# A change to a kernel

A Trainium2 kernel in raw Bass. Each change is traced through the code before it is run; then its result is given, and at the end why.

## The inputs

From the reference program:

~~~python
D_MODEL = 1024
BATCH = 1
SEQ = 512
DEPTH = 2
N_MIXERS = 2
MIX_WIDTH = D_MODEL
X_WIDTH = D_MODEL // 4
N_X_HEADS = 4
X_HEAD_DIM = X_WIDTH // N_X_HEADS
SEQ_MIX_WIDTH = MIX_WIDTH - X_WIDTH
LIN_HEAD_DIM = 128
N_LIN_HEADS = SEQ_MIX_WIDTH // LIN_HEAD_DIM
CONV_WIDTH = 4
CHUNK = 64
SB_HEAD_DIM = 64
N_SB_HEADS = SEQ_MIX_WIDTH // SB_HEAD_DIM
SB_BLOCK = 128
N_MEM = 256
D_FF = 4 * D_MODEL
EPS = 1e-6
N_A_LAYERS = (DEPTH + 1) // 2
N_B_LAYERS = DEPTH // 2
IN_A = 4 * SEQ_MIX_WIDTH + 2 * N_LIN_HEADS + X_WIDTH
IN_B = 3 * SEQ_MIX_WIDTH + X_WIDTH
DEPTH_2 = 1
MEM_LEN = 256
POOL_WIDTH = D_MODEL // 2
POOL_WINDOWS = (2, 4, 8, 16)
POOL_GROUPS = len(POOL_WINDOWS)
POOL_GROUP_WIDTH = POOL_WIDTH // POOL_GROUPS
DIFF_HEADS = 4
DIFF_HEAD_DIM = 64
DIFF_V_DIM = 2 * DIFF_HEAD_DIM
Q_WIDTH = DIFF_HEADS * 2 * DIFF_HEAD_DIM
ATTN_WIDTH = DIFF_HEADS * DIFF_V_DIM
MIX_WIDTH_2 = POOL_WIDTH + ATTN_WIDTH
Q_BLOCK = 128
ROPE_THETA = 10000.0
CROSS_HEADS = 4
NORM_EPS = 1e-6
def setup_inputs(seed=0):
    out = dict(first_inputs(seed))
    for name, value in second_inputs(seed + 1).items():
        if name != "x":
            out[name + "_2"] = value
    return out
def setup_inputs(seed=0):
    import zlib
    import numpy as np
    out = dict(_drawn_inputs(seed))
    spreads = {}
    factors = {'mem_norm': 3.485,
     'dt_bias_a': 8.0,
     'g_mix_2': 8.0,
     'pool_scale_2': 8.0,
     'lambda_q1_2': 8.0,
     'lambda_k1_2': 8.0,
     'lambda_q2_2': 4.113,
     'lambda_k2_2': 8.0,
     'g_subln_2': 34.511,
     'g_cross_2': 8.0,
     'g_mem_2': 8.0,
     'g_mlp_2': 16.411,
     'g_final_2': 8.03}
    for name, (base, spread) in spreads.items():
        noise = np.random.default_rng([zlib.crc32(name.encode()), seed]).standard_normal(out[name].shape)
        drawn = base * np.exp(spread * noise) if base else spread * noise
        out[name] = jnp.asarray(drawn.astype(out[name].dtype))
    for name, factor in factors.items():
        out[name] = (out[name] * factor).astype(out[name].dtype)
    return out
~~~

## The kernel

This version passes the check below. Parts that the changes do not touch are left out, as marked.

~~~python
import numpy as np
import concourse.bass as bass
from concourse import mybir
from contextlib import ExitStack
F32 = mybir.dt.float32
F32R = mybir.dt.float32r
ALU = mybir.AluOpType
ACT = mybir.ActivationFunctionType
AX = mybir.AxisListType
P = 128
S = 512
D = 1024
KD = D // P
NB = S // P
MEM = 256
MB = MEM // P
W = 768
NT = W // P
H_LIN = 6
UC = 256
# ... lines 21 to 31 left out
U0, NU, KIND = {}, {}, []
for _name, _n, _kind in PHASES:
    U0[_name], NU[_name] = len(KIND), _n
# ... lines 35 to 56 left out
NCON = _at
SB_OFF = [0, 512, 1024, 896]
SB_WID = [512, 384, 256, 128]
SB_ALL = 1280
# ... lines 61 to 74 left out
def program(nc, ws, xt_in, memt_in, memt2_in, par_in, con_in, rope_in, rcnt_in, out):
    ctx = ExitStack()
    with ctx:
        def sb(name, shape, dt=F32, scope=ctx, align=32):
            return scope.enter_context(nc.sbuf_tensor(name, shape, dt, align_bytes=align))
        sems = {}
# ... lines 81 to 84 left out
        RSC = sb("RSC", [P, NB])
        EPST = sb("EPST", [P, 1])
        ONE1 = sb("ONE1", [P, 1])
        WARM = sb("WARM", [P, 1])
        MST = sb("MST", [P, 2, 4, NB])
# ... lines 90 to 95 left out
        XT = sb("XT", [P, KD, S])
# ... lines 97 to 99 left out
        Y = sb("Y", [P, KD, S])
# ... lines 101 to 108 left out
        PS = ctx.enter_context(nc.psum_tensor("PS", [P, 8, 512], F32))
        PSF = PS[:, :, :].rearrange("p b n -> p (b n)")
        def con(name, width=P):
            return CON[:, CCOL[name]:CCOL[name] + width]
# ... lines 113 to 126 left out
            CX = sb("CX", [P, 2, S], scope=sc)
            BGT = sb("BGT", [12, S], scope=sc)
            SMALL = sb("SMALL", [P, 8, 24], scope=sc)
            RQK = sb("RQK", [P, 2 * NT, NB], scope=sc)
# ... lines 131 to 141 left out
        with ExitStack() as sc:
            QKB = sb("QKB", [P, 2 * NT, S], scope=sc)
            QB, KB = QKB[:, 0:NT, :], QKB[:, NT:2 * NT, :]
            MO = sb("MO", [P, 2, S], scope=sc)
            VB = sb("VB", [P, NT, NB, P], scope=sc)
            MQB = sb("MQB", [P, 2, S], scope=sc)
            TAIL = sb("TAIL", [P, 2, 640], scope=sc)
            ABUF = sb("ABUF", [P, SB_ALL], scope=sc)
        with ExitStack() as sc:
# ... lines 151 to 156 left out
            LAM = sb("LAM", [P, 8], scope=sc)
            PA = sb("PA", [P, 2, 16 + S], scope=sc)
            DST = sb("DST", [P, 5, 4 * NB], scope=sc)
            DMX = sb("DMX", [P, 2, 2, NB], scope=sc)
# ... lines 161 to 164 left out
        with ExitStack() as sc:
            CQ = sb("CQ", [P, KD, S], scope=sc)
            CQ_END = sb("CQ_END", [P, 4, S], scope=sc)
            CK = sb("CK", [P, KD, MEM], scope=sc)
            CV = sb("CV", [P, MB, D], scope=sc)
# ... lines 170 to 177 stand in the diff
        AW = [ABUF[:, :], YF[:, 2 * SB_ALL:3 * SB_ALL]]
        DP0 = [YF[:, SB_ALL * e:SB_ALL * (e + 1)] for e in range(2)]
        DP1 = YF[:, 2 * SB_ALL:3 * SB_ALL]
# ... lines 181 to 212 left out
        def emptied(kind, u, j, i=None, step=0):
            return lin(EMPTIED[kind][u] + j + 1, 2 * step, i)
# ... lines 215 to 228 left out
        def mlp_tiles(L):
# ... lines 230 to 238 stand in the diff
        def diagonals(ap):
            return ap.rearrange("p (i x n) -> p x i n", i=2, x=5)[:, 3:5, :, :]
        def sb_at(h, i):
            return (5 * h + i, 3 + h, 8 + h)[max(i - 2, 0)] * P
        block = ctx.enter_context(nc.Block())
        @block.sync
        def _(sp):
            for k in range(0, KD, 2):
                sp.dma_start(STG[0][:, k:k + 2, :].rearrange("p k n -> p (k n)"),
                             ws[0, :, k * UC:(k + 2) * UC]).then_inc(sems[f"first{k // 2}"], 16)
# ... lines 249 to 306 left out
            pool.wait_ge(sems["emptied_dve"], emptied("dve", U0["B.mlp"] + 31, 1))
# ... lines 308 to 311 left out
            pool.wait_ge(sems["ma_out"], 16)
# ... lines 313 to 318 left out
        def _(pe):
            I_ = con("ident")
            def mm(o, l, r, start, stop, **kw):
                return pe.matmul(o, l, r, start=start, stop=stop, **kw)
# ... lines 323 to 343 left out
            def wait_bank(u, j, i=None, step=0):
                if u >= 2:
                    kind = KIND[u - 2]
                    pe.wait_ge(sems[f"emptied_{kind}"], emptied(kind, u - 2, j, i, step))
# ... lines 348 to 395 left out
            def memory_rows(u, xh, xl, split=None):
                s = u % 2
                if u == 0:
                    for k in range(KD):
# ... lines 400 to 404 left out
                        for t in range(MB):
                            bank = early_bank(0, t)
# ... lines 407 to 415 left out
                for t in range(MB):
                    if not early:
                        wait_bank(u, t)
                    bank = early_bank(u, t) if early else PS[:, 2 * s + t, 0:UC]
                    xs = slice(t * P, (t + 1) * P)
                    for k in range(KD):
                        if split is not None and t == 0:
                            pe.wait_ge(sems["hl"], split_done(split, k))
                        mm(bank, xh[:, k, xs], WH[s][:, k, :], k == 0, False)
                        mm(bank, xl[:, k, xs], WH[s][:, k, :], False, False)
                        last = mm(bank, xh[:, k, xs], WL[s][:, k, :], False, k == KD - 1)
                    last.then_inc(sems["tile"], 1)
            def value_rows(u, beside):
# ... lines 429 to 437 stand in the diff
                        mm(bank, HL[:, k, xs], WH[s][:, k, :], False, False)
                        last = mm(bank, HH[:, k, xs], WL[s][:, k, :], False, k == KD - 1)
                        if t % 2 and k == KD - 1:
# ... lines 441 to 447 stand in the diff
                        pe.wait_ge(sems["ma_exp"], 2 * (8 * a + i))
                    else:
                        ready()
                    for b in range(2):
                        last = mm(PS[:, sbank, b * MEM:(b + 1) * MEM], blk(q(h), 2 * half + b), k(h), True, True)
                    last.then_inc(sems["ma_s"], 1)
                def turn(i):
                    pe.wait_ge(sems["ma_p"], 8 * a + i + 1)
                    if i:
                        pe.wait_ge(sems["ma_out"], 8 * a + i)
# ... lines 458 to 462 left out
                def weigh(i):
                    h = i // 2
                    pe.wait_ge(sems["ma_pt"], 8 * a + i + 1)
# ... lines 466 to 480 left out
                def scores(h):
                    e = h % 2
                    if h >= 2:
                        pe.wait_ge(sems["ma_exp"], 4 * (8 + h - 1))
                    for b in range(NB):
                        for c in range(chunks):
                            last = mm(PSF[:, (4 * e) * 512 + b * MEM:(4 * e) * 512 + (b + 1) * MEM], blk(q(h, c), b), k(h, c),
                                      c == 0, c == chunks - 1)
                    last.then_inc(sems["ma_s"], 1)
                def turn(h):
                    e = h % 2
                    pe.wait_ge(sems["ma_p"], 16 + h + 1)
                    if h >= 2:
                        pe.wait_ge(sems["ma_out"], 16 + h - 1)
# ... lines 495 to 501 left out
                    pe.wait_ge(sems["ma_pt"], 16 + h + 1)
# ... lines 503 to 520 left out
                        pe.wait_ge(sems["emptied_dve"], emptied("dve", U0[name] + r, j))
# ... lines 522 to 549 left out
            def delta_net():
                def per(n, k, e, g):
                    return lin(2 * (k - 1) + e + 1, 2 * n, g)
                with pe.Fori(0, H_LIN // 2) as g:
# ... lines 554 to 627 left out
                    for e in range(2):
                        pe.wait_ge(sems["ors"], per(1, 1, e, g))
                        for b in range(NB):
                            last = mm(PS[:, 4 * e, b * P:(b + 1) * P], ORT[e][:, 1, b:b + 1].to_broadcast([P, P]), I_, True, True)
# ... lines 632 to 672 stand in the diff
                                  skip_group_check=True)
                    last.then_inc(sems["sb_rc"], 1)
                def apply(n):
                    e, g, c = n % 2, n // 2, n % 2
                    pe.wait_ge(sems["sb_cap"], n + 1)
                    if c == 0 and g >= 2:
                        pe.wait_ge(sems["hl"], split_done("B.mix", g))
                    for i, (t, j) in enumerate(SB_BLOCKS[c]):
                        for h in range(2):
# ... lines 682 to 695 stand in the diff
                if t:
                    pe.wait_ge(sems["rope_sin"], t)
                x = (QC if t < 4 else KC)[:, t % 4, :]
                mm(PS[:, 7, :], con("swap"), x, True, True).then_inc(sems["rope_mm"], 1)
# ... lines 700 to 713 left out
            def layer_c_mixer():
                def scores(h, c):
                    pe.wait_ge(sems["df_exp"], 8 * (h - 1) + 4 * c + 4)
                    for b in (3, 2, 0, 1):
                        o = 1536 * c + DF_OFF[b]
                        last = mm(PSF[:, o:o + DF_WID[b]], QC[64 * c:64 * c + 64, h, b * P:(b + 1) * P],
                                  KC[64 * c:64 * c + 64, h, 0:DF_WID[b]], True, True)
                    last.then_inc(sems["df_s"], 1)
# ... lines 722 to 740 left out
                pe.wait_ge(sems["emptied_dve"], emptied("dve", U0["C.gate"] + 3, 1))
# ... lines 742 to 783 left out
                pe.wait_ge(sems["emptied_act"], emptied("act", U0["AB"[L] + ".mem"], 1))
# ... lines 785 to 805 left out
                    last.then_inc(sems["l2ss"], 1)
                if n == 0:
                    pe.wait_ge(sems["emptied_dve"], emptied("dve", U0["A.bg"], 1))
# ... lines 809 to 818 left out
                                     lambda: pe.wait_ge(sems["emptied_dve"], emptied("dve", U0["A.memq"], 1)))
            for r in range(NU["A.gate"]):
                product(U0["A.gate"] + r, None, 0, HH, HL, between=lambda: beside_gate(2 * r),
                        beside=lambda n: memory_a(16 * r + n))
                beside_gate(2 * r + 1)
            pe.wait_ge(sems["emptied_dve"], emptied("dve", U0["A.gate"] + 2, 1))
# ... lines 825 to 829 left out
            projection("B.qk", split="B.in", norm="B.in")
            projection("B.memq")
            memory_b = memory_beside(1, lambda h: MQB[(h % 2) * 64:(h % 2) * 64 + 64, h // 2, :],
# ... lines 833 to 840 stand in the diff
            mlp(1)
            finish_post("B.post2")
            projection("C.u", split="C.in", norm="C.in")
            projection("C.qk")
# ... lines 845 to 855 left out
                    pe.wait_ge(sems["emptied_act"], emptied("act", U0["C.mem"] + 2 * pr + 1, 1))
# ... lines 857 to 866 left out
            pe.wait_ge(sems["emptied_dve"], emptied("dve", U0["C.cq"] + 3, 1))
# ... lines 868 to 873 left out
        def _(act):
            def A(o, i, f, **kw):
                return act.activation(o, i, f, **kw)
            def split_hi(u, i=None, step=0):
                s = u % 2
                act.wait_ge(sems[f"load{s}"], lin(16 * (u // 2 + s), 8 * step, i))
                if u >= 2:
                    act.wait_ge(sems["tile"], lin(2 * u - 2, 2 * step, i))
                A(WH[s][:, :, :], STG[s][:, :, :], ACT.Copy).then_inc(sems["hi"], 1)
# ... lines 883 to 902 left out
            def units(name, norm=None, evac=None, behind=None, post=None):
                def fn(u, i, step):
                    first = u == U0[name] and i is None
                    if norm and first:
                        root(norm)
                        if u + 2 < UNITS:
                            split_hi(u + 2)
                        factor(norm)
                    if evac:
                        for j in range(2):
                            evac(u, i, step, j)
                    if post and u == U0[name] + NU[name] - 1:
                        root(post)
                    if not (norm and first) and u + 2 < UNITS:
                        split_hi(u + 2, i, step)
                    if behind:
                        behind(u - U0[name])
                run_phase(act, name, fn)
# ... lines 921 to 927 left out
                    A(dst(t), PS[:, 2 * (u % 2) + t, 0:UC], ACT.Copy, scale=RSC[:, t:t + 1]).then_inc(sems["emptied_act"], 1)
# ... lines 929 to 936 left out
                    act.wait_ge(sems["emptied_dve"], emptied("dve", u, j, i, step))
# ... lines 938 to 958 left out
                        act.wait_ge(sems["emptied_dve"], emptied("dve", ub + 28 + r, k % 2))
# ... lines 960 to 965 left out
            def out_tile(name, sums):
                def evac(u, i, step, j):
                    k = 2 * (u - U0[name]) + j
                    act.wait_ge(sems["tile"], 2 * u + j + 1)
                    bank = PS[:, 2 * (u % 2) + j, :]
                    square(sums, k, bank)
                    A(Y[:, k, :], bank, ACT.Copy).then_inc(sems["emptied_act"], 1)
                return evac
# ... lines 974 to 980 stand in the diff
                for b in range(2):
                    A(HALF[e][:, b * MEM:(b + 1) * MEM], PS[:, sbank, b * MEM:(b + 1) * MEM], ACT.Exp, scale=64 ** -0.5,
                      bias=MST[:, e, 1, b:b + 1], accum_out=MST[:, e, 2, b:b + 1]).then_inc(sems["ma_exp"], 1)
            def half_turned(a, i):
# ... lines 985 to 1001 stand in the diff
                    act.wait_ge(sems["ma_nm"], 16 + h + 1)
                    if h >= 2:
                        act.wait_ge(sems["ma_tr"], 16 + h - 1)
                    for b in range(NB):
                        A(PROB[e][:, b * MEM:(b + 1) * MEM], PSF[:, 2048 * e + b * MEM:2048 * e + (b + 1) * MEM], ACT.Exp,
                          scale=scale, bias=MST[:, e, 1, b:b + 1], accum_out=MST[:, e, 2, b:b + 1]).then_inc(sems["ma_exp"], 1)
# ... lines 1008 to 1012 left out
                    A(PROBT[e], PSF[:, 2048 * e + 1024:2048 * e + 2048], ACT.Copy).then_inc(sems["ma_pt"], 1)
# ... lines 1014 to 1018 left out
                    last.then_inc(sems["ma_out"], 1)
# ... lines 1020 to 1028 left out
            def mix_hi(q, k, src):
                A(HH[:, k, :], src, ACT.Copy).then_inc(sems["hh"], 1)
            def delta_net():
                def per(n, k, e, g):
                    return lin(2 * (k - 1) + e + 1, 2 * n, g)
                with act.Fori(0, H_LIN // 2) as g:
# ... lines 1035 to 1043 left out
                    for lv in range(1, 7):
                        for e in range(2):
# ... lines 1046 to 1048 left out
                            A(YT[e], PS[:, 4 * e + 1, :], ACT.Copy).then_inc(sems["lv_yc"], 1)
# ... lines 1050 to 1052 left out
                    for e in range(2):
                        act.wait_ge(sems["ow"], per(1, 1, e, g))
                        A(ORT[e][:, 0, :], ORT[e][:, 0, :], ACT.Sqrt, scale=1.0 / P)\
                            .then_inc(sems["ort"], 1)
                    for e in range(2):
                        act.wait_ge(sems["obc"], per(1, 1, e, g))
# ... lines 1059 to 1087 stand in the diff
                A(HH[:, g, :], PS[:, SB_OUT[g % 2], :], ACT.Copy).then_inc(sems["hh"], 1)
            def values(name, dst):
                def fn(r):
                    for j in range(2):
                        t = 2 * r + j
                        act.wait_ge(sems["vtr"], VIDX[name] + t + 1)
                        A(dst[:, t, :, :].rearrange("p b n -> p (b n)"), PS[:, 5 + t % 2, :], ACT.Copy).then_inc(sems["vrow"], 1)
# ... lines 1095 to 1130 left out
                      scale=RSC[:, t:t + 1]).then_inc(sems["emptied_act"], 1)
# ... lines 1132 to 1152 left out
                act.wait_ge(sems["emptied_dve"], emptied("dve", u, j, i, step))
# ... lines 1154 to 1166 left out
            def square_qk(t):
                if t >= 4:
                    act.wait_ge(sems["l2ss"], t - 3)
                elif t == 0:
                    act.wait_ge(sems["ss"], 2)
                act.wait_ge(sems["silu"], t + 1)
                A(SQ[:, t % 4, :], QKV[:, t, :], ACT.Square).then_inc(sems["l2sq"], 1)
            def decays_1():
                act.wait_ge(sems["bg"], 1)
                A(sm[1], par("a_log", 0, 24), ACT.Exp).then_inc(sems["sc_act"], 1)
                A(sm[5], BG[:, 0:6, :].rearrange("p h b -> p (h b)"), ACT.Exp, scale=-1.0).then_inc(sems["sc_act"], 1)
                act.wait_ge(sems["sc_dve"], 2)
                A(sm[2], sm[2], ACT.Exp, scale=-1.0).then_inc(sems["sc_act"], 1)
                act.wait_ge(sems["sc_act"], 3)
                A(sm[2], sm[2], ACT.Ln, bias=ONE1[:, 0:1]).then_inc(sems["sc_act"], 1)
            def decays_2():
                act.wait_ge(sems["gc_mm"], 1)
                gc = PS[:, 5, 64:88].rearrange("p (h b) -> p h b", b=NB)
                gl = PS[:, 5, 96:120].rearrange("p (h b) -> p h b", b=NB)
                A(SC[:, :, 4, :], gc, ACT.Copy).then_inc(sems["sc_act"], 1)
                A(sm[7], PS[:, 5, 64:88], ACT.Exp).then_inc(sems["sc_act"], 1)
# ... lines 1188 to 1216 stand in the diff
                A(GATES[:, t, :], TMP[t // 3][t % 3][:, :], ACT.Silu).then_inc(sems["gate_silu"], 1)
            act.wait_ge(sems["gate_silu"], NT)
            delta_net()
            for k in range(KD):
                if k < NT:
                    act.wait_ge(sems["gated"], k + 1)
                elif k == NT:
                    act.wait_ge(sems["ma_out"], 8)
# ... lines 1225 to 1230 left out
            units("B.qk", norm="B.in")
            units("B.memq")
            def value_tiles(r, j):
                u = U0["B.v"] + r
# ... lines 1235 to 1258 stand in the diff
            operand("B.mlp", "B.mlp", XT, "pre_mlp1", lambda k: x_new("B.post", k), used=U0["B.mlp"])
            mlp(1)
            operand("C.in", "C.in", XT, "g_mix", lambda k: x_new("B.post2", k), used=U0["C.u"])
            units("C.u", norm="C.in")
            units("C.qk")
            value_units("C.v", VC)
            def gate_sig(u, i, step, j):
                k = 2 * (u - U0["C.gate"]) + j
                act.wait_ge(sems["emptied_dve"], emptied("dve", u, j))
# ... lines 1268 to 1319 left out
                            lambda k: act.wait_ge(sems["emptied_dve"], emptied("dve", U0["C.out"] + k // 2, k % 2)),
# ... lines 1321 to 1329 left out
            act.wait_ge(sems["ma_out"], 20)
# ... lines 1331 to 1339 left out
        def _(dve):
# ... lines 1341 to 1344 left out
            def split_lo(u, i=None, step=0):
                s = u % 2
                dve.wait_ge(sems["hi"], lin(u + 1, step, i))
                tt(WL[s][:, :, :], STG[s][:, :, :], WH[s][:, :, :].bitcast(F32), ALU.subtract).then_inc(sems["lo"], 1)
# ... lines 1349 to 1356 left out
            def units(name, norm=None, evac=None, behind=None, post=False):
                def fn(u, i, step):
                    first = u == U0[name] and i is None
                    if norm and first:
                        invert(norm)
                        split_lo(u + 2)
                        dve.wait_ge(sems["rs"], copies_done(norm))
                    if evac:
                        for j in range(2):
                            dve.wait_ge(sems["tile"], lin(2 * u + j + 1, 2 * step, i))
                            evac(u, i, step, j)
                    if not (norm and first) and u + 2 < UNITS and not (post and u == U0[name] + NU[name] - 1):
                        split_lo(u + 2, i, step)
                    if behind:
                        behind(u - U0[name])
                run_phase(dve, name, fn)
# ... lines 1373 to 1376 left out
                    tt(o, PS[:, 2 * (u % 2) + j, :], RS[:, :], ALU.mult).then_inc(sems["emptied_dve"], 1)
# ... lines 1378 to 1381 left out
                    tt(dst[:, k, :], dst[:, k, :], PS[:, 2 * (u % 2) + j, :], ALU.add).then_inc(sems["emptied_dve"], 1)
# ... lines 1383 to 1392 left out
                    stt(RR[:, t % 2, :], bank, 0.0, RS[:, :], ALU.max, ALU.mult).then_inc(sems["emptied_dve"], 1)
                    dve.wait_ge(sems["emptied_dve"], emptied("dve", u, j, i, step))
# ... lines 1395 to 1400 left out
                    tt(dst[:, t, :], dst[:, t, :], PS[:, 2 * (u % 2) + j, :], ALU.add).then_inc(sems["emptied_dve"], 1)
# ... lines 1402 to 1426 left out
            def post_and_operand(post, gain, q, gain_in, u_next):
# ... lines 1428 to 1430 left out
                    dve.wait_ge(sems["emptied_act"], emptied("act", U0[post[0] + ".out"] + 3, 1))
# ... lines 1432 to 1443 left out
                split_lo(u_next)
# ... lines 1445 to 1451 stand in the diff
            def half_normalise(a, i):
                e, n = i % 2, 8 * a + i
                dve.wait_ge(sems["ma_exp"], 2 * n + 2)
                dve.reciprocal(MST[:, e, 3, 0:2], MST[:, e, 2, 0:2]).then_inc(sems["ma_ri"], 1)
                dve.wait_ge(sems["ma_ri"], n + 1)
                p = HALF[e].rearrange("p (b m) -> p b m", b=2)
                tt(p, p, MST[:, e, 3, 0:2].unsqueeze(2).to_broadcast([P, 2, MEM]), ALU.mult).then_inc(sems["ma_p"], 1)
            def memory_half(a, i):
                half_normalise(a, i)
                if i + 1 < 8:
                    half_top(a, i + 1)
# ... lines 1463 to 1474 left out
                    dve.wait_ge(sems["ma_exp"], 4 * n - 28)
                    dve.reciprocal(MST[:, e, 3, :], MST[:, e, 2, :]).then_inc(sems["ma_ri"], 1)
                    dve.wait_ge(sems["ma_ri"], n + 1)
                    p = PROB[e].rearrange("p (b m) -> p b m", b=NB)
                    tt(p, p, MST[:, e, 3, :].unsqueeze(2).to_broadcast([P, NB, MEM]), ALU.mult).then_inc(sems["ma_p"], 1)
# ... lines 1480 to 1485 left out
            def mix_lo(q, n, src, k=None):
                k = n if k is None else k
                dve.wait_ge(sems["hh"], split_done(q, n))
                tt(HL[:, k, :], src, HH[:, k, :].bitcast(F32), ALU.subtract).then_inc(sems["hl"], 1)
# ... lines 1490 to 1574 left out
            def stick_breaking():
                def softplus(n):
                    e, c = n % 2, n % 2
                    dve.wait_ge(sems["sb_l"], n + 1)
# ... lines 1579 to 1588 left out
                        tt(tail[:, :, 0, :], five[:, :, 1, :], tail[:, :, 1, :], ALU.add).then_inc(sems["sb_t"], 1)
# ... lines 1590 to 1605 stand in the diff
                    t = 2 * (u - U0[name]) + j
                    if t >= 2:
                        dve.wait_ge(sems["vtr"], VIDX[name] + t - 1)
                    tt(Y[:, t % 2, :], PS[:, 2 * (u % 2) + j, :], RS[:, :], ALU.mult).then_inc(sems["emptied_dve"], 1)
# ... lines 1610 to 1635 left out
                tt(CONV_IN[j][:, 3:3 + S], PS[:, 2 * (u % 2) + j, :], RS[:, :], ALU.mult).then_inc(sems["emptied_dve"], 1)
# ... lines 1637 to 1652 left out
                    tt(BGT[:, :], PS[0:12, 2 * (u % 2), :], RS[0:12, :], ALU.mult).then_inc(sems["emptied_dve"], 2)
# ... lines 1654 to 1661 left out
            def decays_1():
                dve.wait_ge(sems["bg_tr"], 1)
                dve.tensor_copy(BG[:, :, :], PS[:, 5, 0:48].rearrange("p (b h) -> p h b", b=NB)).then_inc(sems["bg"], 1)
                dve.wait_ge(sems["bg"], 1)
                sc(tt(sm[0], BG[:, 6:12, :].rearrange("p h b -> p (h b)"), par("dt", 0, 24), ALU.add))
                sc(stt(sm[2], sm[0], -1.0, sm[0], ALU.mult, ALU.max))
                dve.wait_ge(sems["sc_act"], 4)
                sc(stt(sm[3], sm[0], 0.0, sm[2], ALU.max, ALU.add))
                sc(stt(SC[:, :, 0, :], hb(sm[3]), -1.0, hb(sm[1]), ALU.mult, ALU.mult))
                sc(dve.tensor_scalar(sm[5], sm[5], 1.0, None, ALU.add))
                sc(dve.reciprocal(SC[:, :, 1, :], hb(sm[5])))
            def decays_2():
                dve.wait_ge(sems["sc_act"], 7)
                sc(tt(hb(sm[0]), hb(PS[:, 5, 96:120]), SC[:, :, 4, :], ALU.subtract))
                sc(tt(SC[:, :, 5, :], SC[:, :, 1, :], hb(sm[7]), ALU.mult))
                dve.wait_ge(sems["l2rt"], 1)
                sc(stt(SC[:, :, 3, :], RQK[:, 0:6, :], P * P * EPS, RQK[:, 0:6, :], ALU.mult, ALU.mult))
                sc(dve.reciprocal(SC[:, :, 2, :], RQK[:, 6:12, :]))
                dve.wait_ge(sems["sc_act"], 8)
            def gate_tile(u, i, step, j):
# ... lines 1682 to 1702 stand in the diff
                    tt(QKV[:, t, :], QKV[:, t, :], GATES[:, t, :], ALU.mult).then_inc(sems["gated"], 1)
            apply_gates()
            for k in range(KD):
                mix_lo("A.mix", k, QKV[:, k, :] if k < NT else CX[:, k - NT, :])
# ... lines 1707 to 1710 left out
            def qk_tile(u, i, step, j):
# ... lines 1712 to 1716 left out
                stt(o, PS[:, 2 * (u % 2) + j, :], 64 ** -0.5 if t < NT else 1.0, RS[:, :], ALU.mult, ALU.mult)\
                    .then_inc(sems["emptied_dve"], 1)
# ... lines 1719 to 1731 stand in the diff
            mlp(1)
            post_and_operand("B.post2", "post_mlp1", "C.in", "g_mix", U0["C.u"] + 1)
            for n in range(2):
                dve.tensor_tensor_reduce(out=PA[:, n, 64:128], in0=par(("lq1", "lq2")[n], 0, 64), in1=par(("lk1", "lk2")[n], 0, 64),
                                         scale=1.0, scalar=0.0, op0=ALU.mult, op1=ALU.add, accum_out=LAM[:, n:n + 1])\
# ... lines 1737 to 1739 left out
            def pool_windows(g):
# ... lines 1741 to 1745 left out
                    dve.wait_ge(sems["emptied_dve"], emptied("dve", U0["C.u"] + 1, 1))
                else:
                    dve.wait_ge(sems["pool_z"], g)
                for lv in range(g + 1):
                    dve.wait_ge(sems["pool_s"], before + lv)
                    dst = PA[:, lv % 2, :]
# ... lines 1752 to 1922 left out
    con = np.zeros((P, NCON), f)
# ... lines 1924 to 1954 left out
~~~

## The check

Each version is built for the chip and then run in the instruction-level simulator with its race detector on. The run must end, and the outputs must be finite and agree with the reference within bounds. A version can fail by a data race, a semaphore race, a deadlock, NaN or inf, wrong values, a read of memory that it has not written, or a refusal by the build. The simulator fills memory that was never written with NaN and refuses most reads of bytes that still belong to an earlier tile.

## Change 1, to the kernel above

~~~diff
--- before.py
+++ after.py
@@ -170,8 +170,8 @@
         YF = Y[:, :, :].rearrange("p k n -> p (k n)")
         CONV_IN = [YF[:, 0:515], YF[:, 520:1035]]
         CONV_ACC = [YF[:, 1040:1552], YF[:, 1560:2072]]
-        HALF = [YF[:, 512 * e:512 * e + 512] for e in range(2)]
-        HALFT = [YF[:, 1024 + 512 * e:1536 + 512 * e] for e in range(2)]
+        HALF = [YF[:, 2560 + 512 * e:3072 + 512 * e] for e in range(2)]
+        HALFT = [YF[:, 1280 + 512 * e:1792 + 512 * e] for e in range(2)]
         PROB = [YF[:, 1024 * e:1024 * e + 1024] for e in range(2)]
         PROBT = [YF[:, 2048 + 1024 * e:3072 + 1024 * e] for e in range(2)]
         SP = [YF[:, SB_ALL * e:SB_ALL * (e + 1)] for e in range(2)]
@@ -230,9 +230,12 @@
             return (UPH, UPL, HH, HL) if L == 2 else (HH, HL, UPH, UPL)
         POSTS = ["A.post", "A.post2", "B.post", "B.post2"]
         VIDX = {"C.v": 0}
-        MEM_BANKS = (4, 7)
-        GATE_PLACES = {"scores": 1, "turn": 7, "weigh": 9, "every": 5}
-        VALUE_PLACES = {"scores": 4, "turn": 15, "weigh": 19, "every": 10}
+        MEM_BANKS = ((4, 7), (3, 7))
+        GATE_PLACES = {"scores": 0, "turn": 8, "weigh": 12, "every": 5}
+        VALUE_PLACES = {"scores": 1, "turn": 16, "weigh": 24, "every": 10}
+        STICK_PLACE = 62
+        def value_bank(p):
+            return (p + 2) % 3
         SB_BLOCKS = (((3, 0), (3, 1), (3, 2), (3, 3), (0, 0)), ((2, 0), (2, 1), (1, 0), (2, 2), (1, 1)))
         SB_BASE = (2048, 0)
         SB_OUT = (7, 3)
@@ -429,9 +432,14 @@
                 s, r = u % 2, u - U0["B.v"]
                 pe.wait_ge(sems["lo"], u + 1)
                 for t in range(NB):
-                    if t % 2 == 0:
-                        wait_bank(u, t // 2)
-                    bank = PS[:, 2 * s + t // 2, (t % 2) * UC:(t % 2 + 1) * UC]
+                    p = 2 * r + t // 2
+                    if t % 2 == 0 and p == 0:
+                        pe.wait_ge(sems["emptied_dve"], emptied("dve", U0["B.qk"] + 5, 0))
+                    elif t % 2 == 0 and p < 3:
+                        pe.wait_ge(sems["emptied_dve"], emptied("dve", U0["B.memq"], p - 1))
+                    elif t % 2 == 0:
+                        pe.wait_ge(sems["emptied_act"], emptied("act", U0["B.v"] + (p - 3) // 2, (p - 3) % 2))
+                    bank = PS[:, value_bank(p), (t % 2) * UC:(t % 2 + 1) * UC]
                     xs = slice(t * P, (t + 1) * P)
                     for k in range(KD):
                         mm(bank, HH[:, k, xs], WH[s][:, k, :], k == 0, False)
@@ -441,7 +449,7 @@
                             last.then_inc(sems["tile"], 1)
                         beside(32 * r + 8 * t + k)
             def memory_beside(a, q, k, v, places, ready):
-                sbank, tbank = MEM_BANKS
+                sbank, tbank = MEM_BANKS[a]
                 def scores(i):
                     h, half = i // 2, i % 2
                     if i:
@@ -632,41 +640,39 @@
                         last.then_inc(sems["obc"], 1)
                     for e in range(2):
                         pe.wait_ge(sems["o_done"], per(1, 1, e, g))
+            def stick_block(n, h, i, count=1):
+                o = SB_BASE[n % 2] + sb_at(h, i)
+                return PSF[:, o:o + count * P]
+            def stick_scores(n):
+                g, c = n // 2, n % 2
+                if n >= 2:
+                    pe.wait_ge(sems["sb_a"], n - 1)
+                elif n == 1:
+                    pe.wait_ge(sems["emptied_act"], emptied("act", U0["B.v"] + 2, 1))
+                for x, h, i in ((0, 0, 4), (1, 1, 0), (2, 0, 0), (3, 1, 1), (4, 0, 1), (5, 1, 2), (6, 0, 2), (7, 1, 3),
+                                (8, 0, 3), (9, 1, 4)):
+                    t, j = SB_BLOCKS[c][i]
+                    hs = slice(64 * h, 64 * h + 64)
+                    if x == 9:
+                        pe.wait_ge(sems["sb_half"], n + 1)
+                    last = mm(stick_block(n, h, i), KB[hs, g, j * P:(j + 1) * P], QB[hs, g, t * P:(t + 1) * P], x < 3, False,
+                              skip_group_check=True)
+                    if x == 0:
+                        last.then_inc(sems["sb_half"], 1)
+                last.then_inc(sems["sb_z"], 1)
             def stick_breaking():
-                def block(n, h, i, count=1):
-                    o = SB_BASE[n % 2] + sb_at(h, i)
-                    return PSF[:, o:o + count * P]
-                def scores(n):
-                    g, c = n // 2, n % 2
-                    if n >= 2:
-                        pe.wait_ge(sems["sb_a"], n - 1)
-                    elif n == 0:
-                        pe.wait_ge(sems["ma_exp"], 32)
-                    else:
-                        pe.wait_ge(sems["emptied_act"], emptied("act", U0["B.v"] + 2, 1))
-                    for x, h, i in ((0, 0, 4), (1, 1, 0), (2, 0, 0), (3, 1, 1), (4, 0, 1), (5, 1, 2), (6, 0, 2), (7, 1, 3),
-                                    (8, 0, 3), (9, 1, 4)):
-                        t, j = SB_BLOCKS[c][i]
-                        hs = slice(64 * h, 64 * h + 64)
-                        if x == 9:
-                            pe.wait_ge(sems["sb_half"], n + 1)
-                        last = mm(block(n, h, i), KB[hs, g, j * P:(j + 1) * P], QB[hs, g, t * P:(t + 1) * P], x < 3, False,
-                                  skip_group_check=True)
-                        if x == 0:
-                            last.then_inc(sems["sb_half"], 1)
-                    last.then_inc(sems["sb_z"], 1)
                 def tails(n):
                     e, c = n % 2, n % 2
                     pe.wait_ge(sems["sb_t"], n + 1)
                     for h in range(2):
                         if c == 0:
-                            mm(block(n, h, 0, 2), con("neg_ones"), TAIL[:, e, 256 * h:256 * h + 256], False, False,
+                            mm(stick_block(n, h, 0, 2), con("neg_ones"), TAIL[:, e, 256 * h:256 * h + 256], False, False,
                                skip_group_check=True)
-                            mm(block(n, h, 2), con("neg_ones"), SP[e][:, sb_at(h, 3):sb_at(h, 3) + P], False, False, skip_group_check=True)
+                            mm(stick_block(n, h, 2), con("neg_ones"), SP[e][:, sb_at(h, 3):sb_at(h, 3) + P], False, False, skip_group_check=True)
                         else:
-                            mm(block(n, h, 0), con("neg_ones"), TAIL[:, e, 256 * h:256 * h + P], False, False,
+                            mm(stick_block(n, h, 0), con("neg_ones"), TAIL[:, e, 256 * h:256 * h + P], False, False,
                                skip_group_check=True)
-                            mm(block(n, h, 1, 2), con("neg_ones"), diagonals(SP[e])[:, h, :, :], False, False,
+                            mm(stick_block(n, h, 1, 2), con("neg_ones"), diagonals(SP[e])[:, h, :, :], False, False,
                                skip_group_check=True)
                     for o, w in ((0, 512), (512, 512), (1024, 256)):
                         last = mm(PSF[:, SB_BASE[e] + o:SB_BASE[e] + o + w], con("neg_tri"), SP[e][:, o:o + w], False, True,
@@ -682,14 +688,13 @@
                             last = mm(PS[64 * h:64 * h + 64, SB_OUT[g % 2], t * P:(t + 1) * P], VB[:, g, j, 64 * h:64 * h + 64],
                                       AW[e][:, sb_at(h, i):sb_at(h, i) + P], i == 0 and c == 0, j == t, skip_group_check=True)
                     last.then_inc(sems["sb_o"], 1)
-                scores(0)
-                scores(1)
+                stick_scores(1)
                 for n in range(12):
                     tails(n)
                     if n:
                         apply(n - 1)
                     if n + 2 < 12:
-                        scores(n + 2)
+                        stick_scores(n + 2)
                 apply(11)
             def rope_swap(t):
                 pe.wait_ge(sems["emptied_dve"], emptied("dve", U0["C.qk"] + t // 2, t % 2))
@@ -833,8 +838,12 @@
                                      lambda h: KT_MEM[1][(h % 2) * 64:(h % 2) * 64 + 64, h // 2, :],
                                      lambda h, m: V_MEM[1][:, m, h * 64:h * 64 + 64], VALUE_PLACES,
                                      lambda: pe.wait_ge(sems["emptied_dve"], emptied("dve", U0["B.memq"], 1)))
+            def beside_values(n):
+                memory_b(n)
+                if n == STICK_PLACE:
+                    stick_scores(0)
             for r in range(NU["B.v"]):
-                value_rows(U0["B.v"] + r, memory_b)
+                value_rows(U0["B.v"] + r, beside_values)
             stick_breaking()
             projection("B.out", split="B.mix", order=(6, 7, 0, 1, 2, 3, 4, 5))
             finish_post("B.post")
@@ -974,7 +983,7 @@
             def x_new(name, k):
                 act.wait_ge(sems["x_new"], 8 * POSTS.index(name) + k + 1)
             def half_soft(a, i):
-                sbank, e = MEM_BANKS[0], i % 2
+                sbank, e = MEM_BANKS[a][0], i % 2
                 act.wait_ge(sems["ma_nm"], 8 * a + i + 1)
                 if i >= 2:
                     act.wait_ge(sems["ma_tr"], 8 * a + i - 1)
@@ -985,17 +994,20 @@
                 act.wait_ge(sems["ma_tr"], 8 * a + i + 1)
                 if i >= 2:
                     act.wait_ge(sems["ma_o"], 8 * a + i - 1)
-                A(HALFT[i % 2], PS[:, MEM_BANKS[1], :], ACT.Copy).then_inc(sems["ma_pt"], 1)
+                A(HALFT[i % 2], PS[:, MEM_BANKS[a][1], :], ACT.Copy).then_inc(sems["ma_pt"], 1)
             def half_result(a, i, dst):
                 h = i // 2
                 act.wait_ge(sems["ma_o"], 8 * a + i + 1)
                 A(dst[64 * (h % 2):64 * (h % 2) + 64, h // 2, (i % 2) * MEM:(i % 2 + 1) * MEM],
-                  PS[64 * (h % 2):64 * (h % 2) + 64, MEM_BANKS[1], 0:MEM], ACT.Copy).then_inc(sems["ma_out"], 1)
-            def memory_half(a, i, dst):
-                half_turned(a, i)
-                if i + 1 < 8:
-                    half_soft(a, i + 1)
-                half_result(a, i, dst)
+                  PS[64 * (h % 2):64 * (h % 2) + 64, MEM_BANKS[a][1], 0:MEM], ACT.Copy).then_inc(sems["ma_out"], 1)
+            def memory_halves(a, dst, beside):
+                half_soft(a, 0)
+                for i in range(8):
+                    if i < 7:
+                        half_soft(a, i + 1)
+                    half_turned(a, i)
+                    beside(i)
+                    half_result(a, i, dst)
             def cross_attention(dst, scale):
                 def soft(h):
                     e = h % 2
@@ -1059,29 +1071,39 @@
                         A(BT[e], PS[:, 4 * e, :], ACT.Copy).then_inc(sems["obs"], 1)
                     for e in range(2):
                         act.wait_ge(sems["o_done"], per(1, 1, e, g))
+            def stick_size(n):
+                e = n % 2
+                act.wait_ge(sems["sb_z"], n + 1)
+                if n >= 2:
+                    act.wait_ge(sems["sb_rc"], n - 1)
+                A(SP[e], PSF[:, SB_BASE[e]:SB_BASE[e] + SB_ALL], ACT.Abs).then_inc(sems["sb_az"], 1)
+            def stick_exp(n):
+                act.wait_ge(sems["sb_az"], n + 1)
+                A(SP[n % 2], SP[n % 2], ACT.Exp, scale=-1.0).then_inc(sems["sb_e"], 1)
+            def stick_log(n):
+                act.wait_ge(sems["sb_e"], n + 1)
+                A(SP[n % 2], SP[n % 2], ACT.Ln, bias=ONE1[:, 0:1]).then_inc(sems["sb_l"], 1)
             def stick_breaking():
-                def logs(n):
-                    e = n % 2
-                    act.wait_ge(sems["sb_z"], n + 1)
-                    if n >= 2:
-                        act.wait_ge(sems["sb_rc"], n - 1)
-                    A(SP[e], PSF[:, SB_BASE[e]:SB_BASE[e] + SB_ALL], ACT.Abs).then_inc(sems["sb_az"], 1)
-                    act.wait_ge(sems["sb_az"], n + 1)
-                    A(SP[e], SP[e], ACT.Exp, scale=-1.0).then_inc(sems["sb_e"], 1)
-                    act.wait_ge(sems["sb_e"], n + 1)
-                    A(SP[e], SP[e], ACT.Ln, bias=ONE1[:, 0:1]).then_inc(sems["sb_l"], 1)
-                logs(0)
-                logs(1)
+                stick_size(1)
+                stick_exp(1)
+                stick_log(1)
                 for n in range(12):
                     e = n % 2
                     act.wait_ge(sems["sb_rc"], n + 1)
                     if n >= 2:
                         act.wait_ge(sems["sb_o"], n - 1)
                     A(AW[e], PSF[:, SB_BASE[e]:SB_BASE[e] + SB_ALL], ACT.Exp).then_inc(sems["sb_a"], 1)
+                    if n == 2:
+                        for k in (6, 7):
+                            mix_hi("B.mix", k, MO[:, k - NT, :])
                     if n % 2 == 1 and n >= 3:
                         pair_out(n // 2 - 1)
                     if n + 2 < 12:
-                        logs(n + 2)
+                        stick_size(n + 2)
+                        stick_exp(n + 2)
+                        stick_log(n + 2)
+                    if n == 10:
+                        split_hi(U0["B.out"] + 1)
                 pair_out(NT - 1)
             def pair_out(g):
                 act.wait_ge(sems["sb_o"], 2 * g + 2)
@@ -1188,29 +1210,25 @@
                 A(SC[:, :, 7, :], gl, ACT.Exp).then_inc(sems["sc_act"], 1)
                 act.wait_ge(sems["sc_dve"], 7)
                 A(SC[:, :, 6, :], SMALL[:, 0, :].rearrange("p (h b) -> p h b", b=NB), ACT.Exp).then_inc(sems["sc_act"], 1)
-            def within_gate(r):
-                if r == 0:
-                    half_soft(0, 0)
-                memory_half(0, 3 * r, CX)
-                memory_half(0, 3 * r + 1, CX)
-                if r < 2:
-                    square_qk(4 * r + 4)
-                    square_qk(4 * r + 5)
-                    memory_half(0, 3 * r + 2, CX)
-            def behind_gate(r):
-                if r == 0:
+            def beside_memory(i):
+                if i == 0:
+                    square_qk(4)
+                    square_qk(5)
+                elif i == 1:
                     decays_1()
-                if r < 2:
-                    square_qk(4 * r + 6)
-                    square_qk(4 * r + 7)
-                else:
-                    decays_2()
-                    act.wait_ge(sems["l2ss"], 2 * NT)
-                    A(RQK[:, :, :].rearrange("p t b -> p (t b)"), PS[:, 6, 0:48], ACT.Sqrt, bias=EPST[:, 0:1])\
-                        .then_inc(sems["l2rt"], 1)
+                elif i in (2, 5):
+                    split_hi(U0["A.gate"] + i // 2 + 1)
+                elif i in (3, 4, 6):
+                    square_qk((6, 8, 0, 10)[i - 3])
+                    square_qk((7, 9, 0, 11)[i - 3])
+            act.preload_act_table_set("natural_log_exp_and_others")
             for t in range(4):
                 square_qk(t)
-            units("A.gate", evac=lambda u, i, step, j: within_gate(u - U0["A.gate"]) if j == 0 else None, behind=behind_gate)
+            memory_halves(0, CX, beside_memory)
+            split_hi(U0["A.out"] + 1)
+            decays_2()
+            act.wait_ge(sems["l2ss"], 2 * NT)
+            A(RQK[:, :, :].rearrange("p t b -> p (t b)"), PS[:, 6, 0:48], ACT.Sqrt, bias=EPST[:, 0:1]).then_inc(sems["l2rt"], 1)
             act.wait_ge(sems["tile"], 2 * U0["A.out"])
             for t in range(NT):
                 act.wait_ge(sems["emptied_dve"], emptied("dve", U0["A.gate"] + t // 2, t % 2))
@@ -1235,24 +1253,31 @@
                 act.wait_ge(sems["tile"], 2 * u + j + 1)
                 for t in (2 * j, 2 * j + 1):
                     last = A(VB[:, 2 * r:2 * r + 2, t, :],
-                             PS[:, 2 * (u % 2) + j, (t % 2) * UC:(t % 2 + 1) * UC].rearrange("p (a n) -> p a n", a=2), ACT.Copy,
-                             scale=RSC[:, t:t + 1])
+                             PS[:, value_bank(2 * r + j), (t % 2) * UC:(t % 2 + 1) * UC].rearrange("p (a n) -> p a n", a=2),
+                             ACT.Copy, scale=RSC[:, t:t + 1])
                 last.then_inc(sems["emptied_act"], 1)
+            def beside_memory(i):
+                if i == 1:
+                    value_tiles(0, 0)
+                elif i == 2:
+                    value_tiles(0, 1)
+                elif i == 3:
+                    split_hi(U0["B.v"] + 2)
+                elif i == 4:
+                    value_tiles(1, 0)
+                elif i == 5:
+                    value_tiles(1, 1)
+                    stick_size(0)
+                elif i == 6:
+                    stick_exp(0)
+                elif i == 7:
+                    stick_log(0)
             act.preload_act_table_set("natural_log_exp_and_others")
             act.wait_ge(sems["rsc"], sums_done("B.in"))
-            half_soft(1, 0)
-            for r in range(3):
-                memory_half(1, (0, 2, 5)[r], MO)
-                value_tiles(r, 0)
-                memory_half(1, (1, 3, 6)[r], MO)
-                if r:
-                    memory_half(1, (4, 7)[r - 1], MO)
-                value_tiles(r, 1)
-                split_hi(U0["B.v"] + r + 2)
-            act.wait_ge(sems["tile"], 2 * U0["B.out"])
-            act.wait_ge(sems["ma_out"], 16)
-            for k in (6, 7):
-                mix_hi("B.mix", k, MO[:, k - NT, :])
+            memory_halves(1, MO, beside_memory)
+            value_tiles(2, 0)
+            value_tiles(2, 1)
+            split_hi(U0["B.out"])
             stick_breaking()
             A(WARM[:, :], EPST[:, :], ACT.Sqrt)
             units("B.out", evac=out_tile("B.out", "B.post"), post="B.post")
@@ -1445,7 +1470,7 @@
             def half_top(a, i):
                 e, n = i % 2, 8 * a + i
                 dve.wait_ge(sems["ma_s"], n + 1)
-                dve.tensor_reduce(MST[:, e, 0, 0:2], PS[:, MEM_BANKS[0], :].rearrange("p (b m) -> p b m", b=2), AX.X, ALU.max)\
+                dve.tensor_reduce(MST[:, e, 0, 0:2], PS[:, MEM_BANKS[a][0], :].rearrange("p (b m) -> p b m", b=2), AX.X, ALU.max)\
                     .then_inc(sems["ma_max"], 1)
                 dve.wait_ge(sems["ma_max"], n + 1)
                 dve.tensor_scalar(MST[:, e, 1, 0:2], MST[:, e, 0, 0:2], -(64 ** -0.5), None, ALU.mult).then_inc(sems["ma_nm"], 1)
@@ -1590,16 +1615,21 @@
                     else:
                         tt(tail[:, :, 0, :], five[:, :, 1, :], d[:, :, 0, :], ALU.add).then_inc(sems["sb_t"], 1)
                 softplus(0)
+                split_lo(U0["B.out"])
                 softplus(1)
                 for n in range(12):
                     e, g = n % 2, n // 2
                     dve.wait_ge(sems["sb_a"], n + 1)
                     d = diagonals(AW[e])
                     tt(d, d, both("cap"), ALU.min).then_inc(sems["sb_cap"], 1)
+                    if n == 2:
+                        for q, k in enumerate((6, 7)):
+                            mix_lo("B.mix", q, MO[:, k - NT, :], k)
                     if n % 2 == 1 and n >= 3:
                         mix_lo("B.mix", g + 1, PS[:, SB_OUT[(g - 1) % 2], :], g - 1)
                     if n + 2 < 12:
                         softplus(n + 2)
+                split_lo(U0["B.out"] + 1)
                 mix_lo("B.mix", NT + 1, PS[:, SB_OUT[(NT - 1) % 2], :], NT - 1)
             def vstage(name):
                 def evac(u, i, step, j):
@@ -1682,21 +1712,17 @@
                 t = 2 * (u - U0["A.gate"]) + j
                 dve.wait_ge(sems["tile"], 2 * u + j + 1)
                 tt(TMP[t // 3][t % 3][:, :], PS[:, 2 * (u % 2) + j, :], RS[:, :], ALU.mult).then_inc(sems["emptied_dve"], 1)
-            def memory_gate(r):
-                if r == 0:
-                    half_top(0, 0)
-                for i in range(3 * r, min(3 * r + 3, 8)):
-                    memory_half(0, i)
+            half_top(0, 0)
             for r in range(NU["A.gate"]):
                 u = U0["A.gate"] + r
-                memory_gate(r)
+                for i in ((0, 1, 2, 3), (4, 5, 6), (7,))[r]:
+                    memory_half(0, i)
+                    if i == 1:
+                        decays_1()
                 gate_tile(u, None, 0, 0)
                 gate_tile(u, None, 0, 1)
                 split_lo(u + 2)
-                if r == 0:
-                    decays_1()
-                elif r == 2:
-                    decays_2()
+            decays_2()
             delta_net()
             def apply_gates():
                 for t in range(NT):
@@ -1719,13 +1745,10 @@
             units("B.qk", norm="B.in", evac=qk_tile)
             units("B.memq", evac=scaled_to(lambda t: MQB[:, t, :], "B.memq"))
             half_top(1, 0)
-            for r in range(3):
-                for i in ((0, 1), (2, 3, 4), (5, 6, 7))[r]:
-                    memory_half(1, i)
-                split_lo(U0["B.v"] + r + 2)
-            dve.wait_ge(sems["tile"], 2 * U0["B.out"])
-            for n, k in enumerate((6, 7)):
-                mix_lo("B.mix", n, MO[:, k - NT, :], k)
+            for i in range(8):
+                memory_half(1, i)
+                if i == 3:
+                    split_lo(U0["B.v"] + 2)
             stick_breaking()
             units("B.out", post=True)
             post_and_operand("B.post", "post_mix1", "B.mlp", "pre_mlp1", U0["B.mlp"] + 1)
~~~

### Trace

1. Hunks in order.
 - `HALF` moves to YF 2560..3583, `HALFT` to 1280..2303.
 - `MEM_BANKS` becomes per layer, (4,7) and (3,7). Places change; `STICK_PLACE` and `value_bank` are new.
 - PE `value_rows`: banks and waits.
 - PE `stick_scores` is lifted out; its n=0 wait `ma_exp` 32 is dropped.
 - `beside_values` calls `stick_scores(0)` at n=62.
 - ACT: `memory_halves` replaces `memory_half`; stick logs split in three; `mix_hi` of 6,7 moves to n==2; `split_hi(B.out+1)` to n==10; layer A gate phase and layer B value phase are unrolled by hand.
 - DVE: `half_top` bank, split_lo and mix_lo placement, gate loop; two `tile` waits dropped.

2. Buffers in Y, layer B. SP[0] is 0..1279, SP[1] 1280..2559, AW[1] 2560..3839. `stick_size(0)` writes SP[0] while halves 5..7 still use 1280..2303 and 2560..3583, so it is disjoint. `stick_size(1)` overwrites HALFT. PE's last read of HALFT is weigh(7), and `half_result(7)` waits `ma_o` 16 earlier on ACT. AW[1] overwrites HALF, whose last reader is turn(7), waited for by `half_turned(7)`. Ordered.

3. Buffers in Y, layer A. HALFT overlaps CONV_ACC (1040..2071), as the old 1024..2047 did. ACT's turned copies follow DVE and PE work. HALF at 2560 lies beyond every printed layer A alias. Could SQ or TMP live there? Their definitions are left out. SQ at 2048..4095 would already cut CONV_ACC[1], which ends at 2071. Nothing printed shows a clash.

4. Value banks. `(p + 2) % 3` gives p=0..5 → 2,0,1,2,0,1. p=0 waits B.qk+5 tile 0, p=1 and 2 wait B.memq tiles 0 and 1, which fit banks 2,0,1 if B.memq is an even unit. PHASES is left out. Counting 9+1+1+3+4+32=50 units for layer A plus paired memory units gives an even start for B.qk, and six units later an even B.memq. p=3 waits B.v tile 0 (p=0, bank 2), p=4 waits B.v tile 1 (p=1, bank 0), p=5 waits B.v+1 tile 0 (p=2, bank 1). Each matches its bank's previous owner, and ACT reads `value_bank(2 * r + j)`, the same. Bank 3 goes to memory scores only after `ready`, the later memq wait. Closed.

5. Does `stick_scores(0)` need its removed wait? It writes 2048..3327, banks 4 to 6. Memory attention of layer B now holds 3 and 7, so the reason for `ma_exp` 32 has gone. Earlier norm work in 4..6 precedes ACT's `rsc` wait, and PE has by n=62 consumed `ma_exp` counts issued after it. QB and KB are complete: B.memq tile 1 follows all B.qk tiles on DVE. The open value group sits in bank 2, outside these zero regions.

6. Deadlock in layer B. scores(i) is at 10i+1, turn at 10i+16, weigh at 10i+24; the last is 94 of 95.
 - i=0: soft1 needs scores n=11, turned0 n=16, result0 n=24. turn(1), n=26, needs result0.
 - i=2: soft3 n=31, turned2 n=36, tile p=1 done by n=31.
 - i=3: `split_hi(B.v+2)` waits unit B.v, n=31. DVE's `split_lo` after half 3 waits it; ACT needs nm 4 and p 3, both earlier on DVE. PE needs `lo` at n=64.
 - i=5: soft6 n=61, turned5 n=66, `sb_z` 1 from n=62; result5 n=74. PE's p=5 at n=80 needs only value (1,0) from i=4.
 - i=7: turned n=86, weigh n=94.
 No wait points forward.

7. Deadlock in layer A. scores 5i, turn 5i+8, weigh 5i+12; the last is 47, the end of 3×16. The printed calls give `beside_gate(2r)` between tiles and `beside_gate(2r+1)` after each product. Its body is partly left out; two l2ss tiles per call fits 6×2=12.
 - i=0: squares 4,5 need l2ss 1,2, from gate 0 near n=7, after turn n=8 on ACT's side.
 - i=1: ACT decays_1 after turn(1), n=13, which needs result0, n=12. DVE enters decays_1 after half 1, having issued p 1 and nm 2, so neither side starves.
 - i=3: squares 6,7, l2ss 3,4, near n=15. i=4: 8,9. i=6: 10,11, l2ss 8 near n=31; result6 n=42.
 - splits: gate+2 at i=2 (tile n=15), A.out at i=5 (n=31), A.out+1 after the loop: the same three as before, in order.
 - DVE gate_tile r=0 follows halves 0..3; half_top(4) needs scores n=20. PE's third unit needs the gate banks and `lo` from r=0. half_top(7) needs n=35, reached. Progresses.

8. HALF and MST slots with soft run one ahead. soft(i+1) waits nm(i+1), issued after normalise(i), and for i+1≥2 `ma_tr` of half i-1, the slot's previous reader. Bank 7: turn(i+1) waits `ma_out` of half i. scores(i+1) waits `ma_exp` of half i, which also follows DVE's max. Closed.

9. Dropped waits around MO. `mix_hi` at n==2 reads MO written by ACT, without `ma_out` 16. ACT has since waited `sb_az` 2, an increment of its own later `stick_size(1)`. The Trainium skill's PSUM page calls the ScalarE queue strict FIFO and says engine-attached updates fire on completion, and `value_tiles` depends on a last increment covering its predecessor. DVE's `mix_lo` waits `hh`, which follows ACT's `mix_hi`. HH and HL columns 6,7 are last read by PE in B.v+2; ACT waited its tile in `value_tiles(2, 1)`, and DVE inherits that through `hh`.

10. Count order of hh and hl: 6,7 at n==2, pair 0 at n==3 with index 2. apply(4) waits index 2, issued on PE at n=5. DVE reaches n=3 after sb_a 4, and ACT's pair_out(0) needs sb_o 2 from apply(1) at PE n=2. No cycle.

11. Remaining splits. `split_hi(B.out)` waits unit B.v+1; DVE `split_lo(B.out)` stands between softplus 0 and 1, with softplus 0 fed by `stick_log(0)` at i=7. ACT's stick_size(1) needs only PE scores 1, after B.v+2's emptied_act. `split_hi(B.out+1)` at n==10 precedes DVE's lo after n=11. WH/WL slots are guarded by the `tile` wait. `stick_scores(1)` into banks 0..2 waits B.v+2 tile 1, the last ACT read. SB_OUT banks 7 and 3 are written after sb_cap, which follows every memory read on ACT.

12. The riskiest new access is `stick_scores(0)` and SP[0] inside memory attention; disjoint banks 4..6 against 3,7 and YF 0..1279 against 1280 upward close it. The doubt left is hidden aliases of Y in layer A and the hidden `beside_gate` lines. The forecast is that it passes.

Verdict before the run: it passes the check (chance of passing: 77 in 100).

### Result

The version passed the check. It also gave the right result on a Trainium2 chip.

## Why change 1 passed

A near version failed with a data race:

~~~text
RaceCondition: Single-core race (core 0)
WRITE(Y) without proper synchronization with prior op WRITE(Y) which is DVE instruction #679, but this WRITE is only synchronized with DVE instructions through #677.
Prior Instruction I-11572 : DVE TensorTensor wait:S[ma_ri]>=15 out=[dt.float32@Y_set:[[4096, 128], [1, 512]]] in=[dt.float32@Y_set:[[4096, 128], [1, 512]], dt.float32@MST_set+12:[[32, 128], [1, 2], [0, 256]]] op=AluOpType.mult  update:S[ma_p]++1
Current Instruction I-9306 : ACT Activation wait:S[sb_z]>=1 out=[dt.float32@Y_set:[[4096, 128], [1, 1280]]] in=[dt.float32@PS_set+2048:[[4096, 128], [1, 1280]], 0, 1, 0] func=ActivationFunctionType.Abs  update:S[sb_az]++1
~~~

From that version to this one:

~~~diff
--- before.py
+++ after.py
@@ -171,6 +171,6 @@
         CONV_IN = [YF[:, 0:515], YF[:, 520:1035]]
         CONV_ACC = [YF[:, 1040:1552], YF[:, 1560:2072]]
-        HALF = [YF[:, 512 * e:512 * e + 512] for e in range(2)]
-        HALFT = [YF[:, 1024 + 512 * e:1536 + 512 * e] for e in range(2)]
+        HALF = [YF[:, 2560 + 512 * e:3072 + 512 * e] for e in range(2)]
+        HALFT = [YF[:, 1280 + 512 * e:1792 + 512 * e] for e in range(2)]
         PROB = [YF[:, 1024 * e:1024 * e + 1024] for e in range(2)]
         PROBT = [YF[:, 2048 + 1024 * e:3072 + 1024 * e] for e in range(2)]
~~~

The weakest place is `stick_size(0)`, which `beside_memory(5)` now issues on ACT while memory halves 5 to 7 are still in flight. It writes `SP[0]`, columns 0 to 1279 of Y. In this version `HALFT` occupies 1280 to 2303 and `HALF` 2560 to 3583, so no later memory access meets that write.

The near version kept `HALF` at 0 to 1023 and `HALFT` at 1024 to 2047. Its message names the pair. The DVE multiply waits `ma_ri` >= 15, so n = 14 and i = 6, and it writes 512 columns of `HALF[0]`. The ACT Abs waits `sb_z` >= 1 and writes 1280 columns from the same start. Before Abs, `half_soft(1, 6)` waits `ma_nm` 15. After that increment DVE issues the reciprocal, then the multiply, which fits the printed bound: ordered through #677, multiply #679. `half_turned(1, 6)`, which would order the multiply, comes on ACT only after `beside(5)`.

The deciding rule, from the message, is that two engines' writes to the same bytes need a wait that covers the earlier one. In the kernel before the change, the old places were safe because ACT issued `logs(0)` only after all eight halves and `act.wait_ge(sems["ma_out"], 16)`.

The trace in hindsight. The forecast was right. Step 2 decided it: it set `SP[0]` at 0 to 1279 against 1280 to 2303 and 2560 to 3583 for halves 5 to 7, and step 12 named that same access as the riskiest.

Step 1 is false in its DVE line, "two `tile` waits dropped": DVE drops one, and the other `2 * U0["B.out"]` wait goes from ACT.

Step 3 on SQ and TMP, the unit count 50 in step 4, the earlier norm work in step 5 and the body of `beside_gate` in step 7 rested on left-out lines. The pass settles those doubts for this build in the simulator.

To carry over. When an operation is moved forward to run beside another phase, compare its whole scratch range with every alias that phase still uses, and count which increments its engine has waited for at the new place.
